# A change to a kernel

A Trainium2 kernel in raw Bass. Each change is traced through the code before it is run; then its result is given, and at the end why.

## The inputs

From the reference program:

~~~python
D_MODEL = 1024
BATCH = 1
SEQ = 256
DEPTH = 1
CHUNK = 64
Q_BLOCK = 128
RWKV_WIDTH = D_MODEL // 2
RWKV_HEAD = 64
RWKV_HEADS = RWKV_WIDTH // RWKV_HEAD
DECAY_LORA = 64
AAA_LORA = 64
GATE_LORA = 128
DIFF_WIDTH = D_MODEL - RWKV_WIDTH
DIFF_HEAD = 64
DIFF_HEADS = DIFF_WIDTH // (2 * DIFF_HEAD)
MEM_LEN = 256
XATTN_HEADS = 4
XATTN_HEAD = D_MODEL // XATTN_HEADS
N_EXPERTS = 32
TOP_K = 4
D_FF = D_MODEL
SWIGLU_LIMIT = 7.0
SWIGLU_ALPHA = 1.702
MOE_BLOCK = 256
NORM_EPS = 1e-5
GN_EPS = 64e-5
RWKV_COL_SIZES = (RWKV_WIDTH, RWKV_WIDTH, RWKV_WIDTH, DECAY_LORA, AAA_LORA, GATE_LORA)
SHIFT_COLS = sum(RWKV_COL_SIZES)
IN_COLS = SHIFT_COLS + 3 * DIFF_WIDTH
kernel_name = "hybrid_rwkv7_diffattn_moe_block"
_drawn_inputs = setup_inputs
def setup_inputs(seed: int = 0) -> dict:
    key = jax.random.key(seed)
    ks = iter(jax.random.split(key, 40))
    L, D, E, F = DEPTH, D_MODEL, N_EXPERTS, D_FF
    nrm = lambda shape, s: jax.random.normal(next(ks), shape, jnp.float32) * s
    ratio = jnp.linspace(0.0, 1.0, RWKV_WIDTH, dtype=jnp.float32)
    return {
        "x": nrm((BATCH, SEQ, D), 1.0),
        "mem": nrm((BATCH, MEM_LEN, D), 1.0),
        "norm1_g": 1.0 + nrm((L, D), 0.02),
        "w_in": nrm((L, D, IN_COLS), D ** -0.5),
        "mu_shift": jax.random.uniform(next(ks), (L, SHIFT_COLS), jnp.float32),
        "w0": (-6.5 + 5.0 * ratio ** 0.9)[None, :] + nrm((L, RWKV_WIDTH), 0.1),
        "w2": nrm((L, DECAY_LORA, RWKV_WIDTH), 0.1 * DECAY_LORA ** -0.5),
        "a0": nrm((L, RWKV_WIDTH), 0.1),
        "a2": nrm((L, AAA_LORA, RWKV_WIDTH), AAA_LORA ** -0.5),
        "g2": nrm((L, GATE_LORA, RWKV_WIDTH), GATE_LORA ** -0.5),
        "k_k": 0.85 + nrm((L, RWKV_WIDTH), 0.02),
        "k_a": 1.0 + nrm((L, RWKV_WIDTH), 0.02),
        "r_k": nrm((L, RWKV_HEADS, RWKV_HEAD), 0.1),
        "lnx_g": 1.0 + nrm((L, RWKV_WIDTH), 0.02),
        "lnx_b": nrm((L, RWKV_WIDTH), 0.02),
        "lam_q1": nrm((L, DIFF_HEAD), 0.1),
        "lam_k1": nrm((L, DIFF_HEAD), 0.1),
        "lam_q2": nrm((L, DIFF_HEAD), 0.1),
        "lam_k2": nrm((L, DIFF_HEAD), 0.1),
        "subln_g": 1.0 + nrm((L, 2 * DIFF_HEAD), 0.02),
        "w_out": nrm((L, D, D), D ** -0.5),
        "norm2_g": 1.0 + nrm((L, D), 0.02),
        "mem_norm_g": 1.0 + nrm((L, D), 0.02),
        "wq_x": nrm((L, D, D), D ** -0.5),
        "wkv_x": nrm((L, D, 2 * D), D ** -0.5),
        "wo_x": nrm((L, D, D), D ** -0.5),
        "norm3_g": 1.0 + nrm((L, D), 0.02),
        "router_w": nrm((L, D, E), D ** -0.5),
        "router_b": nrm((L, E), 0.01),
        "moe_w1": nrm((L, E, D, 2 * F), D ** -0.5),
        "moe_b1": nrm((L, E, 2 * F), 0.01),
        "moe_w2": nrm((L, E, F, D), F ** -0.5),
        "moe_b2": nrm((L, E, D), 0.01),
        "final_g": 1.0 + nrm((D,), 0.02),
    }
def setup_inputs(seed=0):
    import zlib
    import numpy as np
    out = dict(_drawn_inputs(seed))
    spreads = {}
    factors = {'w2': 4.234,
     'k_k': 4.781,
     'k_a': 2.906,
     'lnx_g': 2.67,
     'norm2_g': 5.141,
     'mem_norm_g': 4.244,
     'moe_b1': 38.543,
     'moe_b2': 44.625,
     'final_g': 8.089,
     'norm3_g': 3.971,
     'router_b': 8.0}
    for name, (base, spread) in spreads.items():
        noise = np.random.default_rng([zlib.crc32(name.encode()), seed]).standard_normal(out[name].shape)
        drawn = base * np.exp(spread * noise) if base else spread * noise
        out[name] = __import__('jax').numpy.asarray(drawn.astype(out[name].dtype))
    for name, factor in factors.items():
        out[name] = (out[name] * factor).astype(out[name].dtype)
    return out
~~~

## The kernel

This version passes the check below. Parts that the changes do not touch are left out, as marked.

~~~python
import itertools
from contextlib import ExitStack
import concourse.bass as bass
from concourse import mybir
F32 = mybir.dt.float32
I32 = mybir.dt.int32
U32 = mybir.dt.uint32
ALU = mybir.AluOpType
ACT = mybir.ActivationFunctionType
AX = mybir.AxisListType
P = 128
T = 256
NT = T // P
D = 1024
KC = D // P
# ... lines 16 to 18 left out
HD = 64
SHIFT = 3 * RW + 64 + 64 + 128
DH = 4
XH = 4
E = 32
# ... lines 24 to 28 left out
EPS = 1e-5
GN_EPS = 64e-5
LAMBDA_INIT = 0.8 - 0.6
XSCALE = (D // XH) ** -0.5
# ... lines 33 to 38 left out
SLOTS = 5
# ... lines 40 to 44 left out
BLK = 64
PASSES = T // BLK
ROWS = [("norm1_g", KC), ("mu_shift", SHIFT // P), ("w0", 4), ("a0", 4), ("k_k", 4), ("k_a", 4), ("r_k", 4),
        ("lnx_g", 4), ("lnx_b", 4), ("norm2_g", KC), ("mem_norm_g", KC), ("norm3_g", KC), ("subln_g", 1)]
ROW = {}
NROWS = 0
for _name, _n in ROWS:
    ROW[_name] = NROWS
    NROWS += _n
# ... lines 54 to 59 left out
ORDER = list(PRE_CHUNKS)
def program(nc, a, out):
    with ExitStack() as ctx:
# ... lines 63 to 65 left out
        def sem(name):
            if name not in sems:
                sems[name] = ctx.enter_context(nc.semaphore(name))
            return sems[name]
# ... lines 70 to 72 left out
        ps = ctx.enter_context(nc.psum_tensor("ps", [P, 8, 512], F32))
        def cut(at, *shape):
            n = 1
            for s in shape:
                n *= s
            assert at + n <= NF
            v = arena[:, at:at + n]
            if len(shape) == 2:
                v = v.rearrange("p (a b) -> p a b", a=shape[0])
            if len(shape) == 3:
                v = v.rearrange("p (a b c) -> p a b c", a=shape[0], b=shape[1])
            if len(shape) == 4:
                v = v.rearrange("p (a b c d) -> p a b c d", a=shape[0], b=shape[1], c=shape[2])
            return v
# ... lines 87 to 99 left out
        H0, XT0, E0, P0, AR0, BT0, KT0, BK0, GT0, QD0 = 0, 2048, 4096, 11264, 14848, 16896, 17920, 18944, 20992, 22016
        h = cut(H0, NT, D)
        xT = cut(XT0, KC, T)
        lw, cs, aa, kk, t1, t2 = (cut(E0 + 1024 * n, NP, T) for n in range(6))
        t3 = cut(QD0 + 2048, NP, T)
        pT = cut(P0, SHIFT // P, T)
        rT, kT, vT = (pT[:, 4 * n:4 * n + 4, :] for n in range(3))
# ... lines 107 to 113 stand in the diff
        Zr = cut(E0, NT, NH, 2 * HD)
        Vn, Bn, Kn = (cut(E0 + 2048 + 1024 * n, NT, RW) for n in range(3))
        Zf = cut(E0 + 5120, NT, NH, 2 * HD)
        LGMH = side(4, NT, NH, 4 * P)
        XTb = side(8, NT, NH, P)
        Z1 = side(9, NT, NH, P)
        Lsb = side(9, NT, NH, P)
        Z2 = cut(BK0, NT, NH, P)
        PhiPsi = side(8, NCH, NP, 2 * HD)
        kmT = side(10, KC, T)
        memT = side(3, KC, T)
        memN = side(4, NT, D)
        vm = side(11, NT, D)
        soft = [cut(XT0 + 1024, 2, 512)] * 2 + [side(11, 2, 2, 512)[:, 1]]
        St = cut(BK0, NCH, NP, HD)
# ... lines 129 to 135 stand in the diff
        atT = [cut(P0 + 2048 + 512 * n, 512) for n in range(2)]
        L16, X16, w16 = (cut(E0 + 5120 + 256 * n, SUB, SUB) for n in range(3))
        rk = cut(E0 + 6144, NP, T)
        krs, kra, krb = (cut(KT0 + 256 * n, T) for n in range(3))
# ... lines 140 to 146 stand in the diff
        x2T = cut(E0 + 2048, KC, T)
        oT = cut(E0 + 2048, KC, T)
        px = [cut(P0 + 1024 * n, 2, 2, T) for n in range(XH // 2)]
        pxT = [cut(AR0 + 1024 * n, NT, 2, T) for n in range(XH // 2)]
        x3T = cut(E0, KC, T)
# ... lines 152 to 157 left out
        M0 = P0
# ... lines 159 to 167 left out
        fing = cut(M0 + 4480, D)
        flat = lambda v: v.rearrange("p a b -> p (a b)")
        units = [flat(ring[:, 4 * u:4 * u + 4, :]) for u in range(3)] + [cut(XT0, UNIT), cut(BT0, UNIT)]
        ident = sb("ident", [P, P])
# ... lines 172 to 177 left out
        ones = sb("ones", [P, P])
# ... lines 179 to 181 left out
        prm = sb("prm", [P, NROWS])
        rws = sb("rws", [P, KC, E])
        rbs = sb("rbs", [P, E])
# ... lines 185 to 188 left out
        st = sb("st", [P, 64])
# ... lines 190 to 197 left out
        drained = [sem(f"bank{b}_drained") for b in range(8)]
        where, count = {}, [0] * 8
        def place(name, bank):
            assert name not in where
            count[bank] += 1
# ... lines 203 to 215 stand in the diff
        chunk("in1")
        for n in range(2):
            place(f"lw{n}", 2 + n)
            place(f"la{n}", 4 + n)
            place(f"lg{n}", 6 + n)
# ... lines 221 to 247 left out
        for nm in ("z2", "z3"):
            for g in range(4):
                place(f"{nm}{g}", 2 + g)
# ... lines 251 to 288 left out
        for n in range(XH // 2):
            for i in range(NT):
                place(f"xs{n}{i}", 2 + 2 * n + i)
# ... lines 292 to 306 left out
        def begin(pe, name):
            b, k = where[name]
            if k > 1:
                pe.wait_ge(drained[b], k - 1)
            return ps[:, b, :]
        def done(ins, name):
            ins.then_inc(filled[where[name][0]], 1)
        def product(eng, name):
            b, k = where[name]
            eng.wait_ge(filled[b], k)
            return ps[:, b, :]
        def drain(ins, name):
            ins.then_inc(drained[where[name][0]], 1)
        def taken(eng, name):
            b, k = where[name]
            eng.wait_ge(drained[b], k)
        landed = [sem(f"slot{s}_landed") for s in range(PRE)]
        unit_landed = [sem(f"unit{u}_landed") for u in range(SLOTS)]
        uses = [len(range(u, UNITS_ALL, SLOTS)) for u in range(SLOTS)]
        eused = sem("expert_units_used")
# ... lines 327 to 343 stand in the diff
                e, t = n // PER, n % PER
                src, dst = (w1v[e, t] if t < 2 else w2v[e]), units[n % SLOTS]
                return (dst, src) if half is None else (dst[:, half * H:(half + 1) * H], src[:, half * H:(half + 1) * H])
            def load(n, half=None):
                sp.dma_start(*unit(n, half)).then_inc(unit_landed[n % SLOTS], 16)
            def released(n, half=1):
                e, t = n // PER, n % PER
                if t == 0:
                    sp.wait_ge(eused, 3 * e + half + 1)
                elif half == 0:
                    sp.wait_ge(eused, 3 * e + t + 1)
                else:
                    sp.wait_ge(sem("hid_filled" if t == 1 else "yy_filled"), e + 1)
            early = [1, 4]
            for n, (w, part) in enumerate(PRE_CHUNKS.values()):
                if n >= PRE:
                    product(sp, ORDER[n - PRE])
                sp.dma_start(ring[:, n % PRE, :], a[w][part]).then_inc(landed[n % PRE], 16)
# ... lines 362 to 374 stand in the diff
                        sp.wait_ge(sem("yT_ready"), NT)
                    load(early.pop(0))
            assert not early
            sp.wait_ge(sem("yy_ready"), 1)
            for c in range(2):
                sp.dma_start(yy[c * BLK:c * BLK + E, :], a["moe_b2"][0][:, c * 512:(c + 1) * 512]).then_inc(sem("b2_in"), 16)
            sp.wait_ge(sem("cross_through"), 1)
            load(2)
            product(sp, "kv7")
            product(sp, "wo2")
            product(sp, "wo3")
            load(0)
            for g in range(4):
                sp.dma_start(b1a[g * E:(g + 1) * E, :], a["moe_b1"][0][:, g * 512:(g + 1) * 512]).then_inc(sem("b1_in"), 16)
            sp.dma_start(fing[:, :], a["final_g"].unsqueeze(0).to_broadcast([P, D])).then_inc(sem("fing_in"), 16)
            product(sp, "logit1")
            load(3)
            for n in range(SLOTS, UNITS_ALL - 1):
                if n in SPLIT:
# ... lines 394 to 396 left out
                    sp.dma_start(*unit(n, 1)).then_inc(sem(f"unit{n}_rest_landed"), 16)
# ... lines 398 to 402 left out
            sp.dma_start(*unit(UNITS_ALL - 1, 1)).then_inc(sem("last_rest_landed"), 16)
            sp.wait_ge(sem("npass_ready"), 1)
            np_ = sp.value_load(npass[0:1, 0:1], min_val=1, max_val=PASSES)
            with sp.If(np_ > 1):
                with sp.Fori(1, np_) as q:
                    sp.wait_ge(sem("yy_filled"), q * E)
                    for n in range(UNITS_ALL):
                        if n >= SLOTS:
                            e, t = (n - SLOTS) // PER, (n - SLOTS) % PER
                            if t == 0:
                                sp.wait_ge(eused, q * (3 * E) + (3 * e + 2))
                            else:
                                sp.wait_ge(sem("hid_filled" if t == 1 else "yy_filled"), q * E + (e + 1))
# ... lines 416 to 418 left out
                    sp.dma_start(*unit(UNITS_ALL - 1, 1)).then_inc(sem("last_rest_landed"), 16)
            for i in range(NT):
                for c in range(2):
                    sp.wait_ge(sem("y_ready"), 2 * i + c + 1)
                    sp.dma_start(out[0, i * P:(i + 1) * P, c * 512:(c + 1) * 512], h[:, i, c * 512:(c + 1) * 512])\
                      .then_inc(sem("out_written"), 16)
            sp.wait_ge(sem("out_written"), 64)
        @block.gpsimd
        def _(pool):
            g = nc.gpsimd
            n = [0]
            def link(ins):
                n[0] += 1
                ins.then_inc(sem("pool_step"), 1)
                pool.wait_ge(sem("pool_step"), n[0])
            link(g.memset(ident[:, :], 0.0))
            link(g.affine_select(out=ident[:, :], in_=ident[:, :], compare_op=ALU.not_equal, fill=1.0, base=0,
                                 pattern=[[-1, P]], channel_multiplier=1))
            pool.sem_inc(sem("ident_ready"), 1)
            g.memset(ones[:, :], 1.0).then_inc(sem("ones_ready"), 1)
# ... lines 439 to 481 left out
            product(pool, "ksum")
# ... lines 483 to 485 left out
        @block.scalar
        def _(act):
            s = nc.scalar
            n = [0]
            def link(ins):
# ... lines 491 to 507 stand in the diff
                src = product(act, name)
                drain(s.activation(dst, view(src) if view else src, ACT.Copy), name)
            two = lambda v: v.rearrange("p (a b) -> p a b", a=2)
            def unshifted(m):
                src = two(product(act, f"in{m}"))
                for q in range(2):
                    j = 2 * m + q
                    s.activation(pT[:, j, :], src[:, q, :], ACT.Identity, scale=mu1[:, j:j + 1]).then_inc(sem("unshifted_ready"), 1)
# ... lines 516 to 523 left out
            for m in range(2):
                for (z, dst, b0) in (("lw", lw, 0), ("la", aa, 4)):
                    src = two(product(act, f"{z}{m}"))
                    for q in range(2):
                        j = 2 * m + q
                        ins = s.activation(dst[:, j, :], src[:, q, :], ACT.Tanh, bias=w0h[:, b0 + j:b0 + j + 1], scale=0.5)
                        if q == 0:
                            link(ins)
                    drain(ins, f"{z}{m}")
# ... lines 533 to 549 left out
            for i in range(NT):
                for q in range(2):
                    copy(Lsb[:, i, q:NH:2, :], f"L{i}{q}", lambda v: v.rearrange("p (h k) -> p h k", h=NP))
                    taken(act, f"L{i}{q}")
# ... lines 554 to 575 left out
            four = lambda v: v.rearrange("p (h k) -> p h k", h=4)
            for q in range(4):
                copy(Z1[:, q // 2, 4 * (q % 2):4 * (q % 2) + 4, :], f"z1{q}", four)
            def exps(u):
# ... lines 580 to 582 left out
                if u == 1:
                    product(act, "at0")
                for c in range(2):
                    src = ps[:, where[f"sc{u}{c}"][0], :]
                    for m, hh in enumerate(heads):
# ... lines 588 to 592 left out
                    drain(ins, f"sc{u}{c}")
                    taken(act, f"sc{u}{c}")
                act.sem_inc(sem("dexp_ready"), 1)
            def head_outputs(u):
# ... lines 597 to 600 left out
                for hh in heads:
                    link(s.activation(osq[:, :], odn[:, i, hh * P:(hh + 1) * P], ACT.Square,
                                      accum_out=st[:, 8 + 4 * i + hh:9 + 4 * i + hh]))
# ... lines 604 to 625 left out
            for i in range(NT):
                for hh in range(DH):
                    link(s.activation(odn[:, i, hh * P:(hh + 1) * P], odn[:, i, hh * P:(hh + 1) * P], ACT.Copy,
                                      scale=st[:, 8 + 4 * i + hh:9 + 4 * i + hh]))
# ... lines 630 to 633 left out
            for i in range(NT):
                o = product(act, f"odT{i}")
                drain(s.activation(xT[:, NP:KC, i * P:(i + 1) * P], four(o), ACT.Copy, scale=lam[:, 5:6]), f"odT{i}")
            act.wait_ge(sem("centred_ready"), 1)
            for hh in range(NH):
                link(s.activation(osq[:, 0:HD], Yn[:, 0, hh * HD:(hh + 1) * HD], ACT.Square, accum_out=st[:, 16 + hh:17 + hh]))
# ... lines 640 to 643 left out
            o = four(product(act, "ynT1"))
            for j in range(NP):
                r = ROW["lnx_g"] + j
                ins = s.activation(xT[:, j, P:T], o[:, j, :], ACT.Identity, scale=prm[:, r:r + 1], bias=prm[:, r + 4:r + 5])
                if j < NP - 1:
                    link(ins)
            drain(ins, "ynT1")
# ... lines 651 to 655 left out
            for m in range(XH // 2):
                for i in range(NT):
                    act.wait_ge(sem("xmax_ready"), 2 * m + i + 1)
                    src = two(ps[:, where[f"xs{m}{i}"][0], :])
                    for q in range(2):
                        col = 4 * m + 2 * i + q
                        ins = s.activation(px[m][:, i, q, :], src[:, q, :], ACT.Exp, scale=st[:, 36 + i:37 + i], bias=xst[:, col:col + 1],
                                           accum_out=xst[:, 8 + col:9 + col])
                        if q == 0:
                            link(ins)
                    drain(ins, f"xs{m}{i}")
# ... lines 667 to 672 left out
            for nm in ("wo2", "wo3", "h2T0", "h2T1"):
                taken(act, nm)
# ... lines 675 to 677 left out
            for i in range(NT):
                s.activation(rt[:, 24 + 4 * i:28 + 4 * i], rt[:, 8 * i:8 * i + 4], ACT.Exp, bias=rt[:, 16 + i:17 + i],
                             accum_out=rt[:, 18 + i:19 + i]).then_inc(sem("gexp_ready"), 1)
            product(act, "gateT")
            s.activation(GT[:, :], ps[:, where["gateT"][0], 0:T], ACT.Copy).then_inc(sem("GT_ready"), 1)
# ... lines 683 to 697 left out
            for i in range(NT):
                act.wait_ge(sem("h_ready"), 3 + i)
                s.activation(cut(P0 + i * D, D), h[:, i, :], ACT.Square, accum_out=st[:, 32 + i:33 + i]).then_inc(sem("out_stat_ready"), 1)
        @block.tensor
        def _(pe):
            t = nc.tensor
            def weights(label):
# ... lines 705 to 715 stand in the diff
                            yield
                    if q == 0:
# ... lines 718 to 725 stand in the diff
                o = begin(pe, label)
                for i in range(NT):
                    before(i)
                    for k in range(KC):
                        ins = t.matmul(o[:, i * WCOL:(i + 1) * WCOL], src[:, k, i * P:(i + 1) * P], w[:, k, :],
                                       start=(k == 0), stop=(k == KC - 1))
                done(ins, label)
            def turn4(name, srcs):
                o = begin(pe, name)
                for q, v in enumerate(srcs):
                    ins = t.transpose(o[:, q * P:(q + 1) * P], v, ident[:, :])
                done(ins, name)
# ... lines 738 to 758 stand in the diff
            pe.wait_ge(sem("const_ready"), 1)
            o = begin(pe, "ksum")
            for j in range(NP):
                ins = t.matmul(o[0:NH, 0:T], hsel[:, j, :], t2[:, j, :], start=(j == 0), stop=(j == NP - 1))
            done(ins, "ksum")
            turned("in1", xT)
# ... lines 765 to 767 left out
            for m in range(2):
                for nm, lo, hi, lw_, rhs in (("lw", 0, 64, lora, 12), ("la", 64, 128, lora, 12), ("lg", 0, 128, g2s, 13)):
                    o = begin(pe, f"{nm}{m}")
# ... lines 771 to 773 left out
                    done(ins, f"{nm}{m}")
            turned("in4", xT)
            pe.wait_ge(sem("knorm_ready"), 1)
            for m in range(2):
                o = begin(pe, f"kb{m}")
                for q in range(2):
                    ins = t.matmul(o[:, q * T:(q + 1) * T], hselT[:, 2 * m + q, :], krs[0:NH, :], start=True, stop=True)
                done(ins, f"kb{m}")
            for m in (5, 7, 8, 9, 10):
                turned(f"in{m}", xT)
            pe.wait_ge(sem("ab_ready"), 1)
            for i in range(NT):
                tok = slice(i * P, (i + 1) * P)
                oL = [begin(pe, f"L{i}{q}") for q in range(2)]
                for hh in range(NH):
                    j, q = hh // 2, hh % 2
                    rows = slice(q * HD, (q + 1) * HD)
                    ins = t.matmul(oL[q][:, j * P:(j + 1) * P], AR[rows, j, i, 0, :], BT[rows, j, tok], start=True, stop=True)
                    if j == NP - 1:
                        done(ins, f"L{i}{q}")
            pe.wait_ge(sem("ops_ready"), 1)
            for i in range(NT):
                tok = slice(i * P, (i + 1) * P)
                turn4(f"nat{i}0", [AR[:, j, i, 0, :] for j in range(NP)])
                turn4(f"nat{i}1", [vT[:, j, tok] for j in range(NP)])
                turn4(f"nat{i}2", [Bd[:, j, tok] for j in range(NP)])
                turn4(f"nat{i}3", [Kd[:, j, tok] for j in range(NP)])
                if i == 0:
                    natural("in11", xT)
            def chunk_products(i):
                tok = slice(i * P, (i + 1) * P)
                for hh in range(NH):
                    j, q = hh // 2, hh % 2
                    rows = slice(q * HD, (q + 1) * HD)
                    ar = AR[rows, j, i, :, :].rearrange("p a b -> p (a b)")
                    o = begin(pe, f"LGMH{i}{hh}")
                    t.matmul(o[:, 0:T], BT[rows, j, tok], ar, start=True, stop=True)
# ... lines 811 to 818 stand in the diff
            for m in range(2):
                o = begin(pe, f"bo{m}")
                done(t.matmul(o[:, :], onesbd[:, :], rk[:, 2 * m:2 * m + 2, :].rearrange("p a b -> p (a b)"), start=True, stop=True), f"bo{m}")
            def scores(u):
                i, heads = UNITS[u]
                w = P * (i + 1)
                o = [begin(pe, f"sc{u}{c}") for c in range(2)]
                for m, hh in enumerate(heads):
                    for c in range(2):
                        rows = slice(c * HD, (c + 1) * HD)
                        ins = t.matmul(o[c][:, m * w:(m + 1) * w], qd[rows, hh, i * P:(i + 1) * P], kd[rows, hh, 0:w], start=True, stop=True)
                        if m == len(heads) - 1:
                            done(ins, f"sc{u}{c}")
            def turn_weights(u):
                pe.wait_ge(sem("attn_ready"), u + 1)
                turn4(f"at{u}", [soft[u][:, 0, m * P:(m + 1) * P] for m in range(4)])
            def values(u):
                i, heads = UNITS[u]
                oo = begin(pe, f"od{u}")
                taken(pe, f"at{u}")
                for m, hh in enumerate(heads):
# ... lines 840 to 842 left out
                done(ins, f"od{u}")
            for i in range(NT):
                o = begin(pe, f"MV{i}")
                for hh in range(NH):
                    if hh == 0:
                        taken(pe, f"LGMH{i}7")
                        taken(pe, f"LGMH{i}6")
                        taken(pe, f"LGMH{i}5")
                        taken(pe, f"LGMH{i}4")
                        taken(pe, f"nat{i}1")
                    ins = t.matmul(o[:, hh * HD:(hh + 1) * HD], LGMH[:, i, hh, 2 * P:3 * P], Vn[:, i, hh * HD:(hh + 1) * HD],
                                   start=True, stop=True)
                done(ins, f"MV{i}")
            pe.wait_ge(sem("XT_in"), 16 * (P // SUB))
            def pairs(nm, left, right, before):
                for g in range(4):
                    before(g)
                    o = begin(pe, f"{nm}{g}")
# ... lines 861 to 863 left out
                    done(ins, f"{nm}{g}")
            pairs("z1", lambda i, hh: XTb[:, i, hh, :], lambda i, hh: Zr[:, i, hh, :], lambda g: taken(pe, f"MV{g // 2}"))
            for m in range(7, 13):
                taken(pe, f"in{m}")
            scores(0)
            pairs("z2", lambda i, hh: LGMH[:, i, hh, 0:P], lambda i, hh: Z1[:, i, hh, :], lambda g: taken(pe, f"z1{g}"))
            pairs("z3", lambda i, hh: XTb[:, i, hh, :], lambda i, hh: Z2[:, i, hh, :], lambda g: taken(pe, f"z2{g}"))
            for q in range(4):
                taken(pe, f"z3{q}")
            for i in range(NT):
                tok = slice(i * P, (i + 1) * P)
                o = begin(pe, f"Rh{i}")
# ... lines 876 to 879 left out
                done(ins, f"Rh{i}")
                o = begin(pe, f"yz{i}")
# ... lines 882 to 885 left out
                done(ins, f"yz{i}")
# ... lines 887 to 889 left out
            for i in range(NT):
                chunks = [c for c in range(4 * i, 4 * i + 4) if c < NCH - 1]
                os_ = {c: begin(pe, f"PP{c}") for c in chunks}
                for j in range(NP):
                    for step, c, q in itertools.product(range(3), chunks, range(2)):
# ... lines 895 to 911 left out
            for i in range(NT):
                oy = [begin(pe, f"Y{i}{q}") for q in range(2)]
                for c in range(4 * i, 4 * i + 4):
# ... lines 915 to 918 left out
                    if 0 < c < NCH - 1:
                        taken(pe, f"PP{c}")
                        o = [begin(pe, f"S{c}{q}") for q in range(2)]
                        for j in range(NP):
                            for q in range(2):
                                rows = slice(q * HD, (q + 1) * HD)
# ... lines 925 to 930 left out
                    for j in range(NP):
                        for q in range(2):
                            rows = slice(q * HD, (q + 1) * HD)
# ... lines 934 to 951 left out
            for m in range(4):
                natural(f"out{m}", xT, lambda i: pe.wait_ge(sem("yT_ready"), i + 1))
# ... lines 954 to 1000 left out
            pe.wait_ge(sem("router_in"), 32)
# ... lines 1002 to 1036 left out
            def scatter():
                for i in range(NT):
                    for c in range(2):
                        rows = slice(c * BLK, (c + 1) * BLK)
# ... lines 1041 to 1061 left out
            def expert(it, j, landings, q_, last=False):
# ... lines 1063 to 1076 left out
                for u in range(2):
                    w = arrived(u)
                    for k in range(4 * u, 4 * u + 4):
                        for b in range(2):
                            for c in range(2):
                                f0 = (k % 4) * SLOT + b * F + c * 512
                                col = (k % 4) * P + (k // 4) * BLK
                                ins = t.matmul(ps[c * BLK:(c + 1) * BLK, 4 + b, :], xeT[:, col:col + BLK], w[:, f0:f0 + 512],
                                               start=False, stop=(k == KC - 1), skip_group_check=True)
# ... lines 1086 to 1097 left out
                for m in range(4):
                    ins = t.transpose(ps[:, 7, m * P:(m + 1) * P], ac[:, m * P:(m + 1) * P], ident[:, :])
# ... lines 1100 to 1104 left out
                for k in range(KC):
                    col = (k % 4) * P + (k // 4) * BLK
                    for c in range(2):
                        f0 = k * D + c * 512
                        ins = t.matmul(ps[c * BLK:(c + 1) * BLK, 7, :], acT[:, col:col + BLK], w[:, f0:f0 + 512],
                                       start=(k == 0), stop=(k == KC - 1), skip_group_check=True)
# ... lines 1111 to 1130 left out
            for i in range(NT):
                for c in range(2):
                    rows = slice(c * BLK, (c + 1) * BLK)
                    ins = t.matmul(ps[:, 2 * i + c, :], GT[rows, i * P:(i + 1) * P], yy[rows, :], start=False, stop=True,
# ... lines 1135 to 1137 left out
        def _(dve):
            v = nc.vector
            n = [0]
            def link(ins):
                n[0] += 1
                ins.then_inc(sem("dve_step"), 1)
                dve.wait_ge(sem("dve_step"), n[0])
            def dlink(ins, name):
                drain(ins, name)
                taken(dve, name)
            four = lambda x: x.rearrange("p (h k) -> p h k", h=4)
            two = lambda x: x.rearrange("p (a b) -> p a b", a=2)
            def rsqrt(y, x, s1, s2):
                link(v.tensor_scalar(s1, x, -0.5, None, ALU.mult))
                link(v.tensor_scalar(y.bitcast(I32), x.bitcast(I32), -0.5, 1597463007.0, ALU.mult, ALU.add))
                for _ in range(3):
                    link(v.tensor_tensor(s2, y, y, ALU.mult))
                    link(v.tensor_tensor(s2, s2, s1, ALU.mult))
                    link(v.scalar_tensor_tensor(out=y, in0=s2, scalar=1.5, in1=y, op0=ALU.add, op1=ALU.mult))
            def rstd(c0, c1, width, eps):
# ... lines 1158 to 1185 stand in the diff
                src = two(product(dve, f"in{m}"))
                shifts[0] += 1
                dve.wait_ge(sem("unshifted_ready"), 2 * shifts[0])
                for q in range(2):
                    j = 2 * m + q
                    mu = prm[:, ROW["mu_shift"] + j:ROW["mu_shift"] + j + 1]
                    ins = v.scalar_tensor_tensor(out=pT[:, j, 1:T], in0=src[:, q, 0:T - 1], scalar=mu, in1=pT[:, j, 1:T],
# ... lines 1193 to 1195 left out
                dlink(ins, f"in{m}")
                dve.sem_inc(sem("shifted_ready"), 1)
            pr = lambda nm, j: prm[:, ROW[nm] + j:ROW[nm] + j + 1]
            shift(2)
            shift(3)
            for j in range(NP):
                ins = v.tensor_scalar(kk[:, j, :], kT[:, j, :], pr("k_k", j), None, ALU.mult)
# ... lines 1203 to 1214 stand in the diff
            dve.sem_inc(sem("lam_sum_ready"), 1)
            shift(0)
            o = product(dve, "ksum")
            dlink(v.tensor_scalar(krs[0:NH, :], o[0:NH, 0:T], 1e-24, None, ALU.max), "ksum")
            rsqrt(krs[0:NH, :], krs[0:NH, :], kra[0:NH, :], krb[0:NH, :])
            dve.sem_inc(sem("knorm_ready"), 1)
            shift(1)
            for m in range(2):
                taken(dve, f"lw{m}")
# ... lines 1224 to 1233 left out
            for m in range(2):
                taken(dve, f"la{m}")
            link(v.tensor_scalar(aa[:, :, :], aa[:, :, :], 0.5, 0.5, ALU.mult, ALU.add))
            for m in range(2):
                o = two(product(dve, f"kb{m}"))
                kv = kk[:, 2 * m:2 * m + 2, :]
                dlink(v.tensor_tensor(kv, o, kv, ALU.mult), f"kb{m}")
# ... lines 1241 to 1246 left out
            product(dve, "lg1")
            for j in range(NP):
                ins = v.tensor_tensor(t34[:, j], tail[:, j, :].unsqueeze(2).to_broadcast([P, NCH, CH]), cs4[:, j], ALU.subtract)
# ... lines 1250 to 1269 left out
            for i in range(NT):
                o = product(dve, f"nat{i}2")
                drain(v.tensor_copy(Bn[:, i, :], o), f"nat{i}2")
                o = product(dve, f"nat{i}3")
                drain(v.tensor_copy(Kn[:, i, :], o), f"nat{i}3")
            def masked(i):
                for hh in range(NH):
                    o = product(dve, f"LGMH{i}{hh}")
                    drain(v.tensor_tensor(LGMH[:, i, hh, :], o, masks[:, :, :].rearrange("p a b -> p (a b)"), ALU.mult), f"LGMH{i}{hh}")
# ... lines 1279 to 1281 left out
            for r in range(1, SUB):
                link(v.tensor_tensor(w16[:, 0:r, 0:r], X16[:, 0:r, 0:r], L16[:, r:r + 1, 0:r].to_broadcast([P, r, r]), ALU.mult))
                link(v.reduce_sum(X16[:, 0:r, r:r + 1], w16[:, 0:r, 0:r], AX.X))
            dve.sem_inc(sem("X16_ready"), 1)
            for j in range(NP):
                ins = v.scalar_tensor_tensor(out=rk[:, j, :], in0=rT[:, j, :], scalar=pr("r_k", j), in1=kT[:, j, :],
# ... lines 1288 to 1291 left out
            for m in range(2):
                o = two(product(dve, f"bo{m}"))
                dlink(v.tensor_tensor(bv[:, 2 * m:2 * m + 2, :], o, vT[:, 2 * m:2 * m + 2, :], ALU.mult), f"bo{m}")
            link(v.tensor_scalar(lam[:, 5:6], prm[:, ROW["subln_g"]:ROW["subln_g"] + 1], 1.0 - LAMBDA_INIT, None, ALU.mult))
# ... lines 1296 to 1325 left out
            for q in range(4):
                i, h0 = q // 2, 4 * (q % 2)
                o = four(product(dve, f"z3{q}"))
                drain(v.tensor_tensor(Zf[:, i, h0:h0 + 4, :], o, Z1[:, i, h0:h0 + 4, :], ALU.add), f"z3{q}")
            for i in range(NT):
                o = four(product(dve, f"Rh{i}"))
                drain(v.tensor_tensor(RhT[:, :, i * P:(i + 1) * P], o, AR[:, :, i, 1, :], ALU.add), f"Rh{i}")
# ... lines 1333 to 1357 left out
            for c in range(1, NCH - 1):
# ... lines 1359 to 1361 left out
                for q in range(2):
                    rows = slice(q * HD, (q + 1) * HD)
# ... lines 1364 to 1396 left out
            def take_half(s, q, dst, g):
                for i in range(NT):
                    nm = f"{s}T{2 * i + q}"
                    o = four(product(dve, nm))
                    drain(v.tensor_tensor(dst[:, 4 * q:4 * q + 4, i * P:(i + 1) * P], o, gbc(g, 4 * q, 4), ALU.mult), nm)
# ... lines 1402 to 1432 left out
            for m in range(XH // 2):
                for i in range(NT):
                    nm = f"xp{m}{i}"
# ... lines 1436 to 1445 left out
            v.tensor_copy(onehot[:, :], identE[:, 0:1].to_broadcast([P, BLK])).then_inc(sem("onehot_ready"), 1)
            dve.wait_ge(sem("router_in"), 32)
            for i in range(NT):
                drain(v.scalar_tensor_tensor(out=lg[:, i, :], in0=product(dve, f"logit{i}")[:, 0:E], scalar=st[:, 6 + i:7 + i],
# ... lines 1450 to 1476 left out
            v.tensor_copy(selg[:, :, :].rearrange("p i (q c) -> p i q c", q=2)[:, :, :, 0:E],
                          gate[:, :, :].unsqueeze(2).to_broadcast([P, NT, 2, E])).then_inc(sem("gates_ready"), 1)
            o = product(dve, "pos")
# ... lines 1480 to 1483 left out
            for i in range(NT):
                v.tensor_scalar(sel[:, i, :], iota[:, 0:BLK], postv[i][:, 0:1], st[:, 6 + i:7 + i], ALU.is_equal, ALU.mult).then_inc(sem("sel_ready"), 1)
# ... lines 1486 to 1490 left out
            dlink(v.tensor_copy(npass[0:1, 0:1], rt[0:1, 49:50]), "pos")
# ... lines 1492 to 1495 left out
            r = ROW["norm3_g"]
            gains = prm[:, r:r + KC].rearrange("p (c m) -> p m c", c=2).unsqueeze(3).to_broadcast([P, 4, 2, BLK])
# ... lines 1498 to 1503 left out
            with dve.Fori(0, np_) as q_:
                with dve.Fori(0, E) as e:
# ... lines 1506 to 1511 left out
                    for i in range(NT):
                        v.tensor_scalar(sel[:, i, :], iota[:, 0:BLK], postv[i][:, bass.ds(it + 1, 1)], st[:, 6 + i:7 + i], ALU.is_equal, ALU.mult)\
# ... lines 1514 to 1517 left out
                    v.tensor_copy(onehot[:, :], identE[:, bass.ds(e + 1, 1)].to_broadcast([P, BLK])).then_inc(sem("onehot_ready"), 1)
# ... lines 1519 to 1536 left out
            rstd(32, 34, D, EPS)
            dve.wait_ge(sem("fing_in"), 16)
            for i in range(NT):
                for c in range(2):
                    cols = slice(c * 512, (c + 1) * 512)
                    v.scalar_tensor_tensor(out=h[:, i, cols], in0=h[:, i, cols], scalar=st[:, 32 + i:33 + i], in1=fing[:, cols],
                                           op0=ALU.mult, op1=ALU.mult).then_inc(sem("y_ready"), 1)
_INS = ["x", "mem", "norm1_g", "w_in", "mu_shift", "w0", "w2", "a0", "a2", "g2", "k_k", "k_a", "r_k", "lnx_g", "lnx_b",
        "lam_q1", "lam_k1", "lam_q2", "lam_k2", "subln_g", "w_out", "norm2_g", "mem_norm_g", "wq_x", "wkv_x", "wo_x",
        "norm3_g", "router_w", "router_b", "moe_w1", "moe_b1", "moe_w2", "moe_b2", "final_g"]
def kernel(**inputs):
    import numpy as _np
    import concourse.bacc as _bacc
    from concourse import mybir as _mybir
    from concourse.bass_utils import run_bass_kernel_spmd as _run
    nc = _bacc.Bacc("TRN2", target_bir_lowering=False, num_devices=1)
    arrays, aps = {}, {}
    def in_chunks(v):
        return v[0].reshape(KC, P, -1, WCOL).transpose(2, 1, 0, 3).reshape(-1, P, SLOT)
    packed = {name: in_chunks for name in ("wkv_x", "w_in", "w_out", "wq_x", "wo_x")} | {
# ... lines 1557 to 1564 stand in the diff
    out = nc.dram_tensor("out_0", (1, T, D), F32, kind="ExternalOutput").ap()
    program(nc, aps, out)
    r = _run(nc, [arrays], core_ids=[0])
    return r.results[0]["out_0"]
~~~

## The check

Each version is built for the chip and then run in the instruction-level simulator with its race detector on. The run must end, and the outputs must be finite and agree with the reference within bounds. A version can fail by a data race, a semaphore race, a deadlock, NaN or inf, wrong values, a read of memory that it has not written, or a refusal by the build. The simulator fills memory that was never written with NaN and refuses most reads of bytes that still belong to an earlier tile.

## Change 1, to the kernel above

~~~diff
--- before.py
+++ after.py
@@ -107,7 +107,7 @@
         AR = cut(AR0, NP, NT, 2, P)
         BT, KT = cut(BT0, NP, T), cut(KT0, NP, T)
         Bd, Kd = cut(BK0, NP, T), cut(BK0 + 1024, NP, T)
-        xs = cut(BK0, NT, D)
+        xdiag, mdiag = (cut(BK0 + NT * P * n, NT, P) for n in range(2))
         gT = cut(GT0, NP, T)
         qd, kd = cut(QD0, DH, T), cut(QD0 + 1024, DH, T)
         vd = cut(QD0 + 2048, NT, RW)
@@ -129,7 +129,6 @@
         RhT = cut(BT0, NP, T)
         Y0 = cut(KT0, NT, RW)
         Yn = cut(P0 + 1024, NT, RW)
-        prow = cut(GT0, P)[0:NROWS, :]
         lamv = cut(GT0 + 256, 4, HD)
         lora = cut(QD0 + 2048, RW)
         g2s = cut(QD0 + 2560, RW)
@@ -140,7 +139,7 @@
         odn = cut(XT0, NT, RW)
         dsq = cut(P0 + 3072, 512)
         osq = side(11, P)
-        squares = cut(P0, D)
+        squares, squares2 = cut(P0, D), cut(P0 + D, D)
         sd = cut(P0 + 3072, NP, HD)
         bv = rT
         qx = cut(E0, KC, T)
@@ -203,13 +202,10 @@
             where[name] = (bank, count[bank])
         def chunk(label, bank=None):
             place(label, ORDER.index(label) % 2 if bank is None else bank)
-        for n in range(4):
-            place(f"xT{n}", 2 + n)
-        place("prm", 6)
+        place("x_factors", 2)
         chunk("in2")
         chunk("in3")
-        for n in range(4):
-            place(f"memT{n}", 2 + n)
+        place("mem_factors", 3)
         chunk("in6")
         chunk("in0")
         place("ksum", 6)
@@ -327,17 +323,13 @@
         def gbc(name, n0, n):
             r = ROW[name] + n0
             return prm[:, r:r + n].unsqueeze(2).to_broadcast([P, n, P])
-        def rows_dma(eng, rows):
-            for name, n in rows:
-                src = a[name]
-                src = src[0].rearrange("h n -> (h n)") if name == "r_k" else src[0]
-                eng.dma_start(prow[ROW[name]:ROW[name] + n, :], src.rearrange("(r p) -> r p", p=P)).then_inc(sem("rows_in"), 16)
         block = ctx.enter_context(nc.Block())
         @block.sync
         def _(sp):
             for i in range(NT):
                 sp.dma_start(h[:, i, :], a["x"][0, i * P:(i + 1) * P, :]).then_inc(sem(f"x{i}_in"), 16)
-            rows_dma(sp, ROWS[7:])
+            sp.dma_start(xT.rearrange("p k t -> p (k t)"), a["x_turned"]).then_inc(sem("xT_in"), 16)
+            sp.dma_start(prm[:, :], a["rows"]).then_inc(sem("rows_in"), 16)
             w1v, w2v = a["moe_w1"], a["moe_w2"]
             H = UNIT // 2
             def unit(n, half=None):
@@ -362,13 +354,13 @@
                 if n == 1:
                     sp.dma_start(memN[:, :, :], a["mem"][0].rearrange("(i p) d -> p i d", p=P)).then_inc(sem("mem_in"), 16)
                 if n == 2:
+                    sp.dma_start(memT.rearrange("p k t -> p (k t)"), a["mem_turned"]).then_inc(sem("memT_in"), 16)
                     sp.dma_start(lora[0:64, :], a["w2"][0]).then_inc(sem("lora_in"), 16)
                     sp.dma_start(lora[64:128, :], a["a2"][0]).then_inc(sem("lora_in"), 16)
                     sp.dma_start(g2s[:, :], a["g2"][0]).then_inc(sem("lora_in"), 16)
                     sp.dma_start(rws[:, :, :], a["router_w"][0].rearrange("(k p) e -> p k e", p=P)).then_inc(sem("router_in"), 16)
-                    sp.dma_start(rbs[:, :], a["router_b"].to_broadcast([P, E])).then_inc(sem("router_in"), 16)
-                    for m, name in enumerate(("lam_q1", "lam_k1", "lam_q2", "lam_k2")):
-                        sp.dma_start(lamv[:, m, :], a[name].to_broadcast([P, HD])).then_inc(sem("lam_in"), 16)
+                    sp.dma_start(rbs[:, :], a["router_b"]).then_inc(sem("router_in"), 16)
+                    sp.dma_start(lamv.rearrange("p m k -> p (m k)"), a["lam_rows"]).then_inc(sem("lam_in"), 16)
                 if n >= ORDER.index("out0") + PRE and early:
                     if n == ORDER.index("out0") + PRE:
                         sp.wait_ge(sem("mixers_through"), 1)
@@ -491,17 +483,15 @@
                 n[0] += 1
                 ins.then_inc(sem("act_step"), 1)
                 act.wait_ge(sem("act_step"), n[0])
-            rows_dma(act, ROWS[0:7])
             def sumsq(src, col):
                 for i in range(NT):
                     link(s.activation(squares[:, :], src[:, i, :], ACT.Square, accum_out=st[:, col + i:col + i + 1]))
                 act.sem_inc(sem("stat_ready"), 1)
             act.wait_ge(sem("ones_ready"), 1)
             link(s.activation(st[:, 63:64], ones[:, 0:1], ACT.Square))
-            for i in range(NT):
-                act.wait_ge(sem(f"x{i}_in"), 16)
-                link(s.activation(squares[:, :], h[:, i, :], ACT.Square, accum_out=st[:, 2 + i:3 + i]))
-                act.sem_inc(sem("x_stat_ready"), 1)
+            act.wait_ge(sem("x0_in"), 16)
+            s.activation(squares[:, :], h[:, 0, :], ACT.Square, accum_out=st[:, 2:3]).then_inc(sem("x_stat_ready"), 1)
+            act.wait_ge(sem("x_stat_ready"), 1)
             act.wait_ge(sem("mem_in"), 16)
             sumsq(memN, 0)
             def copy(dst, name, view=None):
@@ -705,11 +695,13 @@
                 n = ORDER.index(label)
                 pe.wait_ge(landed[n % PRE], 16 * (n // PRE + 1))
                 return ring[:, n % PRE, :].rearrange("p (k n) -> p k n", k=KC)
-            def turned_parts(label, src):
+            def turned_parts(label, src, before=lambda k: None):
                 w = weights(label)
                 o = begin(pe, label)
                 for q in range(2):
                     for k in range(KC):
+                        if q == 0:
+                            before(k)
                         ins = t.matmul(o[:, q * T:(q + 1) * T], w[:, k, q * P:(q + 1) * P], src[:, k, :],
                                        start=(k == 0), stop=(k == KC - 1))
                         if k == KC // 2 - 1:
@@ -718,8 +710,8 @@
                         yield
                 done(ins, label)
                 yield
-            def turned(label, src):
-                for _ in turned_parts(label, src):
+            def turned(label, src, before=lambda k: None):
+                for _ in turned_parts(label, src, before):
                     pass
             def natural(label, src, before=lambda i: None):
                 w = weights(label)
@@ -738,21 +730,17 @@
             def turn_half(s, q, src):
                 for i in range(NT):
                     turn4(f"{s}T{2 * i + q}", [src[:, i, (4 * q + m) * P:(4 * q + m + 1) * P] for m in range(4)])
-            def turn_rows(s, src):
-                for i in range(NT):
-                    pe.wait_ge(sem(f"{s}_scaled"), i + 1)
-                    for q in range(2):
-                        turn4(f"{s}T{2 * i + q}", [src[:, i, (4 * q + m) * P:(4 * q + m + 1) * P] for m in range(4)])
-            pe.wait_ge(sem("ident_ready"), 1)
-            turn_rows("x", xs)
-            pe.wait_ge(sem("rows_in"), 16 * len(ROWS))
-            o = begin(pe, "prm")
-            done(t.transpose(o[:, 0:NROWS], prow[:, :], ident[0:NROWS, 0:NROWS]), "prm")
-            for q in range(4):
-                taken(pe, f"xT{q}")
-            turned("in2", xT)
+            def factors(nm, diag):
+                pe.wait_ge(sem(f"{nm}_diag_ready"), 1)
+                o = begin(pe, f"{nm}_factors")
+                for i in range(NT):
+                    ins = t.matmul(o[:, i * P:(i + 1) * P], ones[:, :], diag[:, i, :], start=True, stop=True)
+                done(ins, f"{nm}_factors")
+            pe.wait_ge(sem("ones_ready"), 1)
+            factors("x", xdiag)
+            turned("in2", xT, lambda k: pe.wait_ge(sem("xT_ready"), k + 1))
             turned("in3", xT)
-            turn_rows("mem", memN)
+            factors("mem", mdiag)
             turned("in6", xT)
             turned("in0", xT)
             pe.wait_ge(sem("kksq_ready"), 1)
@@ -811,8 +799,7 @@
                     done(t.matmul(o[:, T:2 * T], KT[rows, j, tok], ar, start=True, stop=True), f"LGMH{i}{hh}")
             chunk_products(0)
             natural("in12", xT)
-            for q in range(4):
-                taken(pe, f"memT{q}")
+            pe.wait_ge(sem("memT_ready"), 1)
             turned("kv0", memT)
             chunk_products(1)
             pe.wait_ge(sem("rk_ready"), 1)
@@ -1158,28 +1145,35 @@
                 x = st[:, c0:c1]
                 link(v.tensor_scalar(x, x, 1.0 / width, eps, ALU.mult, ALU.add))
                 rsqrt(x, x, wk[:, 0:c1 - c0], wk[:, 32:32 + c1 - c0])
-            def take_rows(s, dst, g):
-                for i in range(NT):
-                    for q in range(2):
-                        nm = f"{s}T{2 * i + q}"
-                        o = four(product(dve, nm))
-                        drain(v.tensor_tensor(dst[:, 4 * q:4 * q + 4, i * P:(i + 1) * P], o, gbc(g, 4 * q, 4), ALU.mult), nm)
-            for i in range(NT):
-                dve.wait_ge(sem("x_stat_ready"), i + 1)
-                rstd(2 + i, 3 + i, D, EPS)
-                v.tensor_scalar(xs[:, i, :], h[:, i, :], st[:, 2 + i:3 + i], None, ALU.mult).then_inc(sem("x_scaled"), 1)
-            o = product(dve, "prm")
-            for q in range(4):
-                product(dve, f"xT{q}")
-            dlink(v.tensor_copy(prm[:, :], o[:, 0:NROWS]), "prm")
-            take_rows("x", xT, "norm1_g")
+            def spread(nm, c0, diag):
+                rstd(c0, c0 + NT, D, EPS)
+                for i in range(NT):
+                    ins = v.tensor_scalar(diag[:, i, :], ident[:, :], st[:, c0 + i:c0 + i + 1], None, ALU.mult)
+                ins.then_inc(sem(f"{nm}_diag_ready"), 1)
+            def scale_turned(nm, dst, g, then):
+                o = product(dve, f"{nm}_factors")[:, 0:T]
+                for k in range(KC):
+                    r = ROW[g] + k
+                    ins = v.scalar_tensor_tensor(out=dst[:, k, :], in0=dst[:, k, :], scalar=prm[:, r:r + 1], in1=o,
+                                                 op0=ALU.mult, op1=ALU.mult)
+                    then(k, ins)
+            dve.wait_ge(sem("x1_in"), 16)
+            v.scalar_tensor_tensor(out=squares2[:, :], in0=h[:, 1, :], scalar=1.0, in1=h[:, 1, :], op0=ALU.mult, op1=ALU.mult,
+                                   accum_out=st[:, 3:4]).then_inc(sem("x1_stat_ready"), 1)
+            dve.wait_ge(sem("x1_stat_ready"), 1)
+            dve.wait_ge(sem("x_stat_ready"), 1)
+            dve.wait_ge(sem("ident_ready"), 1)
+            spread("x", 2, xdiag)
+            dve.wait_ge(sem("xT_in"), 16)
+            dve.wait_ge(sem("rows_in"), 16)
+            scale_turned("x", xT, "norm1_g", lambda k, ins: ins.then_inc(sem("xT_ready"), 1))
+            dve.wait_ge(sem("xT_ready"), KC)
+            dve.sem_inc(drained[where["x_factors"][0]], 1)
             link(v.tensor_scalar(mu1[:, :], prm[:, ROW["mu_shift"]:ROW["mu_shift"] + 14], -1.0, 1.0, ALU.mult, ALU.add))
             dve.sem_inc(sem("mu_ready"), 1)
             link(v.tensor_scalar(w0h[:, :], prm[:, ROW["w0"]:ROW["w0"] + 8], 0.5, None, ALU.mult))
             dve.wait_ge(sem("stat_ready"), 1)
-            rstd(0, 2, D, EPS)
-            for i in range(NT):
-                v.tensor_scalar(memN[:, i, :], memN[:, i, :], st[:, i:i + 1], None, ALU.mult).then_inc(sem("mem_scaled"), 1)
+            spread("mem", 0, mdiag)
             dve.wait_ge(sem("const_ready"), 1)
             shifts = [0]
             def shift(m):
@@ -1203,12 +1197,16 @@
             link(ins)
             link(v.tensor_tensor(t2[:, :, :], kk[:, :, :], kk[:, :, :], ALU.mult))
             dve.sem_inc(sem("kksq_ready"), 1)
-            take_rows("mem", memT, "mem_norm_g")
+            dve.wait_ge(sem("memT_in"), 16)
+            scale_turned("mem", memT, "mem_norm_g",
+                         lambda k, ins: drain(ins, "mem_factors") if k == KC - 1 else None)
+            taken(dve, "mem_factors")
+            dve.sem_inc(sem("memT_ready"), 1)
             shift(6)
             dve.wait_ge(sem("gd_tanh_ready"), 1)
             link(v.tensor_scalar(pT[:, 13, :], pT[:, 13, :], 0.5, 0.5, ALU.mult, ALU.add))
             dve.sem_inc(sem("gd_ready"), 1)
-            dve.wait_ge(sem("lam_in"), 64)
+            dve.wait_ge(sem("lam_in"), 16)
             for m in range(2):
                 link(v.tensor_tensor(lamv[:, 2 * m, :], lamv[:, 2 * m, :], lamv[:, 2 * m + 1, :], ALU.mult))
                 link(v.reduce_sum(lam[:, m:m + 1], lamv[:, 2 * m, :], AX.X))
@@ -1557,8 +1555,17 @@
         "moe_w1": lambda v: v[0].reshape(E, 2, 4, P, 2 * F).transpose(0, 1, 3, 2, 4).reshape(E, 2, P, UNIT),
         "moe_w2": lambda v: v[0].reshape(E, KC, P, D).transpose(0, 2, 1, 3).reshape(E, P, UNIT),
     }
-    for name in _INS:
-        v = _np.asarray(inputs[name])
+    rows = [_np.asarray(inputs[name]).reshape(n, P) for name, n in ROWS]
+    extra = {
+        "x_turned": _np.asarray(inputs["x"])[0].reshape(T, KC, P).transpose(2, 1, 0).reshape(P, KC * T),
+        "mem_turned": _np.asarray(inputs["mem"])[0].reshape(T, KC, P).transpose(2, 1, 0).reshape(P, KC * T),
+        "rows": _np.concatenate(rows, axis=0).T,
+        "router_b": _np.broadcast_to(_np.asarray(inputs["router_b"]).reshape(1, E), (P, E)),
+        "lam_rows": _np.broadcast_to(_np.concatenate([_np.asarray(inputs[n]).reshape(1, HD) for n in
+                                                      ("lam_q1", "lam_k1", "lam_q2", "lam_k2")], axis=1), (P, 4 * HD)),
+    }
+    for name in [n for n in _INS if n not in extra and n not in ROW and not n.startswith("lam_")] + list(extra):
+        v = extra[name] if name in extra else _np.asarray(inputs[name])
         v = _np.ascontiguousarray(packed[name](v) if name in packed else v)
         arrays[f"in_{name}"] = v
         aps[name] = nc.dram_tensor(f"in_{name}", v.shape, _mybir.dt.from_np(v.dtype), kind="ExternalInput").ap()
~~~

### Trace

1. Diff in order.
   - Views: `xs` gives way to `xdiag` and `mdiag` (256 columns each at BK0 = 18944). `prow` goes. `squares2` is added at P0+1024.
   - Banks: `xT0..3`, `prm` and `memT0..3` go. `x_factors` is in bank 2, `mem_factors` in bank 3.
   - SP: `rows_dma` goes. New DMAs fill xT, prm and memT; router_b and lamv become plain copies.
   - ACT: the row DMAs go, and only x row block 0 is squared.
   - PE: `before(k)` hook, `factors` instead of transposes, `memT_ready` before `kv0`.
   - DVE: `spread`, `scale_turned`, squares of x block 1, `lam_in` 64 becomes 16.
   - Host: the `extra` arrays.

2. Host layouts. `x[0].reshape(T, KC, P).transpose(2, 1, 0)` gives element [p,k,t] = x[t, 128k+p]. The old path put the transpose of column block 4q+m at `dst[:, 4q+m, i*P:...]`, the same layout. Rows: 8+14+7·4+3·8+1 = 75 = NROWS, concatenated in ROWS order and transposed to (128, 75), so column ROW[name]+j holds block j. `lam_rows` is (128, 256), with 64 columns per vector, matching `lamv` [4, 64]. `router_b` is (128, 32), matching `rbs`. Names dropped from the host list are those in ROW and the lam ones; the printed users of them, `rows_dma` and the lam loop, are gone. `final_g` is not in ROW and stays.

3. Does any column of memory get two owners early? xdiag is 18944..19199 and mdiag 19200..19455, inside BK0..20991, where Bd, Kd, Z2 and St live later. PE reads mdiag in `factors("mem", …)`, and DVE passes `product(dve, "mem_factors")` before `memT_ready` and `shift(6)`. The Bd writers are in omitted lines, but `ops_ready` work needs shifted projections such as shift(0) and shift(1), which follow that product on DVE. Hence the mdiag read precedes work that derives from them. The xdiag read ends even earlier.

4. squares2 is 12288..13311, which is pT blocks 4..7. ACT writes these in `unshifted(2)` and `unshifted(3)` after `product(act, "in2")`. That product needs PE to pass `xT_ready`, which DVE raises only after `x1_stat_ready`. So the DVE write completed first. ACT's own `squares` covers blocks 0..3: x0 ends at the `x_stat_ready` wait on ACT itself, then mem squares use `link`. No two engines meet there.

5. x statistics. ACT writes `st[:, 2:3]` after `x0_in`; DVE writes `st[:, 3:4]` after `x1_in`. DVE waits `x1_stat_ready` and `x_stat_ready` at 1, so `rstd(2, 4)` reads both. The Trainium skill says a DVE drain is not a visibility fence for same-engine reads; the semaphore wait is there, and `rsqrt` links each step. The accumulator form has both inputs in h at partition 0, so the two-quadrant hang does not apply. Does `accum_out` sum here? The printed lines do not define this form's reducer, which is a residual doubt about the values, not a shown fault.

6. `spread`: two tensor_scalar writes read `ident` after `ident_ready`; the increment rides on i=1. VectorE is strict FIFO by the skill and the passing loop over `kk` links only its last write likewise, so diag 0 is done too. PE waits `ones_ready`, then `x_diag_ready`, then `out[m,n] = sum_k 1·diag[k,n]`, which is factor n on every partition: bank 2, columns 0..127 and 128..255. The second start clears has_written bits, not data, and nothing accumulates.

7. `scale_turned("x")`: needs filled[2] ≥ 1, `xT_in` ≥ 16, `rows_in` ≥ 16 (one DMA each). Operands: in0 SBUF, in1 PSUM, scalar SBUF, so one PSUM tensor, legal. k=0 raises xT_ready to 1 and PE's k=0 matmul of q=0 may go; k=3 raises it to 4; k=7 to 8. For q=1 all eight are already met. In-place writes to block k+1 touch other bytes than block k being read. PE writes the in2 bank (0 or 1) while DVE reads bank 2: no collision.

8. Drained counts. DVE waits `xT_ready` ≥ 8 and then increments drained[2] to 1. Next in bank 2 is lw0 with k=2, waiting drained ≥ 1. For mem, k=7 drains bank 3 to 1, `taken(dve, …)` waits on it, and lw1 in bank 3 waits for 1. ksum becomes the first in bank 6 in place of second; its k comes from `place`, so filled and drained shift together. la0 and la1 open banks 4 and 5 with no wait, and no earlier product sits there now.

9. Could PE and DVE deadlock? PE: x factors, in2, in3, mem factors, in6. DVE reaches `spread("mem")` after `stat_ready`, which ACT raises after `mem_in`, a DMA at n = 1. In3's bank is the other parity or freed by `shift`; ORDER's start is omitted, but the first two chunk places are in2 and in3. Then `const_ready` and shift(2) and shift(3) need only in2 and in3. In6 waits for the drain of an earlier chunk, given by a shift that waits on nothing from in6. DVE's mem scaling needs mem_factors, issued before in6. No cycle.

10. memT: `side(3, …)` is loaded at n=2. It must be outside the chunk ring, since it has to outlive many chunk loads in the passing code. The unit loads that could cover it come after the attention products. PE waits `memT_ready` ≥ 1, raised after the scaled writes are confirmed by drained[3].

11. Removed waits. PE lost `ident_ready`, yet its first transpose comes after `x_diag_ready`, which DVE raises after waiting on `ident_ready`. PE lost the wait for all rows; prm is now read only after DVE's `rows_in`, and mu1 and w0h follow it. ACT lost `x1_in`; its later reads of `h` come after DVE products.

12. Weighing: no fault follows from the printed lines. The riskiest new access is PE reading xT block k while DVE still scales later blocks; `pe.wait_ge(sem("xT_ready"), k + 1)` closes it. The remaining doubts are the accumulator's reducer and omitted users of dropped names. The forecast is that the version passes.

Verdict before the run: it passes the check (chance of passing: 87 in 100).

### Result

The version passed the check. It also gave the right result on a Trainium2 chip.

## Why change 1 passed

A near version deadlocked:

~~~text
DeadlockException: Deadlock detected!
simulate(): machine quiescent with 44 timeline(s) still parked — deadlock:
  core 0 I-1320: parked on SemWait { wait: SyncWait { sync_type: semaphore, id: 110, ant_name: Some("bank2_drained"), wait_mode: sem_ge_imm, wait_value: Some(1), wait_reg: None }, receive_overhead_ns: 29 }
  core 0 I-3638: parked on SemWait { wait: SyncWait { sync_type: semaphore, id: 110, ant_name: Some("bank2_drained"), wait_mode: sem_ge_imm, wait_value: Some(2), wait_reg: None }, receive_overhead_ns: 11 }
[cut]
~~~

From that version to this one:

~~~diff
--- before.py
+++ after.py
@@ -1168,4 +1168,6 @@
             dve.wait_ge(sem("rows_in"), 16)
             scale_turned("x", xT, "norm1_g", lambda k, ins: ins.then_inc(sem("xT_ready"), 1))
+            dve.wait_ge(sem("xT_ready"), KC)
+            dve.sem_inc(drained[where["x_factors"][0]], 1)
             link(v.tensor_scalar(mu1[:, :], prm[:, ROW["mu_shift"]:ROW["mu_shift"] + 14], -1.0, 1.0, ALU.mult, ALU.add))
             dve.sem_inc(sem("mu_ready"), 1)
~~~

The easiest place to break is the return of bank 2. `place("x_factors", 2)` makes the factors its first product, and `place(f"lw{n}", 2 + n)` makes `lw0` its second. The code's rule in `begin` is `pe.wait_ge(drained[b], k - 1)`, so `lw0` needs `bank2_drained` at 1.

`scale_turned("x", …)` spends each instruction's increment on `xT_ready`, so no drain goes to bank 2 there. The added pair supplies it: `dve.wait_ge(sem("xT_ready"), KC)` and `dve.sem_inc(drained[where["x_factors"][0]], 1)`. The wait makes all eight reads of the bank finish before the count rises, so PE cannot overwrite factors still being read. The mem call needs no such pair, since its lambda drains `mem_factors` at `k == KC - 1`.

The near version lacks exactly those two lines. Its message shows a wait for `bank2_drained` at 1, which by `begin` is `lw0` on PE, and another at 2, which fits `taken(dve, f"lw{m}")` on DVE, since `lw0` is the bank's second product and its drain would make the count 2. Nothing else could supply the first count, so the 44 timelines stayed parked.

The early matmuls are safe too: `lambda k: pe.wait_ge(sem("xT_ready"), k + 1)` holds chunk k until its scaled write completed.

The trace in hindsight. The forecast was right. Step 8 decided it: it counted `lw0` as k=2 in bank 2 and found the `xT_ready` wait at 8 followed by the increment that gives `drained[2]` its 1. That is the line whose absence deadlocked the near version. Step 7 correctly closed the overlap of scaling and matmuls.

Step 10 rested on left-out lines for where `side(3, …)` lies, and step 3 on left-out writers of `Bd`. The result settles the doubt in step 5 about what `accum_out` reduces, since the values agreed in the check and on the chip, and the doubt about omitted users of dropped names, since the build accepted the program.

To carry over. When a changed consumer gives its instructions' one increment to a new per-chunk semaphore, check that the PSUM bank's own drained count is still raised, after the last read, before the bank's next product waits for it.
